# A change to a kernel

A Trainium2 kernel in raw Bass. Each change is traced through the code before it is run; then its result is given, and at the end why.

## The inputs

From the reference program:

~~~python
D_MODEL = 1024
BATCH = 1
SEQ = 128
DEPTH = 2
DEC_BATCH = 1
DEC_SEQ = 256
PAST_LEN = 128
GRID_W = 64
CONV_DIM = 256
CONV_WIDTH = 3
NA_HEADS = 4
NA_HEAD_DIM = 64
NA_DIM = NA_HEADS * NA_HEAD_DIM
NA_WIN_ROWS = 8
NA_WIN_COLS = 16
ML_HEADS = 4
ML_HEAD_DIM = 128
ML_DIM = ML_HEADS * ML_HEAD_DIM
ML_CHUNK = 64
N_DIRS = 2
N_GROUPS = 4
EXPERTS_PER_GROUP = 4
N_EXPERTS = N_GROUPS * EXPERTS_PER_GROUP
TOP_K = 2
EXPERT_FF = 512
ROPE_BASE = 10000.0
ATTN_BLOCK = 128
EPS = 1e-6
N_MOD = 6
SPLIT_POINTS = (CONV_DIM, 2 * CONV_DIM, 3 * CONV_DIM,
                3 * CONV_DIM + NA_DIM, 3 * CONV_DIM + 2 * NA_DIM, 3 * CONV_DIM + 3 * NA_DIM,
                3 * CONV_DIM + 3 * NA_DIM + ML_DIM, 3 * CONV_DIM + 3 * NA_DIM + 2 * ML_DIM,
                3 * CONV_DIM + 3 * NA_DIM + 3 * ML_DIM, 3 * CONV_DIM + 3 * NA_DIM + 4 * ML_DIM)
IN_COLS = 3 * CONV_DIM + 3 * NA_DIM + 4 * ML_DIM + 2 * N_DIRS * ML_HEADS
MIX_DIM = CONV_DIM + NA_DIM + ML_DIM
~~~

The reference program's inputs, by name, type and shape:

~~~text
x_prompt: float32 [1, 128, 1024]
x_sample: float32 [1, 256, 1024]
cache_k: float32 [1, 2, 128, 4, 64]
cache_v: float32 [1, 2, 128, 4, 64]
state_C: float32 [1, 2, 2, 4, 128, 128]
state_n: float32 [1, 2, 2, 4, 128]
state_m: float32 [1, 2, 2, 4]
c: float32 [1, 1024]
c_ctx: float32 [1024]
w_mod: float32 [2, 1024, 6144]
b_mod: float32 [2, 6144]
ln1_g: float32 [2, 1024]
w_in: float32 [2, 1024, 3600]
conv_w: float32 [2, 3, 256]
na_rpb: float32 [2, 4, 15, 31]
ml_gate_b: float32 [2, 2, 2, 4]
ml_norm_g: float32 [2, 512]
w_out: float32 [2, 1024, 1024]
ln2_g: float32 [2, 1024]
w_rg: float32 [2, 1024, 4]
b_rg: float32 [2, 4]
w_re: float32 [2, 1024, 16]
b_re: float32 [2, 16]
w_gate: float32 [2, 16, 1024, 512]
w_up: float32 [2, 16, 1024, 512]
w_down: float32 [2, 16, 512, 1024]
final_g: float32 [1024]
~~~

## The kernel

This version passes the check below. Parts that the changes do not touch are left out, as marked.

~~~python
from contextlib import ExitStack
import numpy as np
import concourse.bass as bass
from concourse import mybir
ALU = mybir.AluOpType
ACT = mybir.ActivationFunctionType
F32 = mybir.dt.float32
F32R = mybir.dt.float32r
I32 = mybir.dt.int32
AX = mybir.AxisListType
P = 128
BIG = 2.0 ** 100
# ... lines 13 to 19 left out
PAIRS = 8
# ... lines 21 to 24 left out
C_IDENT, C_MEAN = 0, P
# ... lines 26 to 46 left out
def mixing_steps(layer):
# ... lines 48 to 76 left out
    for i in reversed([i for i, step in enumerate(steps) if step[0] == "mod" and step[2] % 4 == 3]):
        steps.insert(i + 2, ("mod_turn", *steps[i][1:]))
    return steps
def constant_table():
# ... lines 81 to 93 left out
    for half in range(2):
        tok = half * P + i
        pos = np.stack([tok // GRID_W, tok % GRID_W], -1).astype(np.float32)
        ang = (pos[:, :, None] * inv).astype(np.float32).reshape(P, 2 * nf)
        t[:, C_ROPE + half * P:C_ROPE + half * P + 64] = np.cos(ang)
        t[:, C_ROPE + half * P + 64:C_ROPE + (half + 1) * P] = np.sin(ang)
# ... lines 100 to 113 left out
class Banks:
    def __init__(self, full, drained):
        self.full, self.drained = full, drained
        self.at, self.used = {}, [0] * BANKS
    def place(self, name, bank):
        assert name not in self.at
        self.at[name] = (bank, self.used[bank])
        self.used[bank] += 1
    def wait_free(self, pe, name):
        bank, n = self.at[name]
        if n > 0:
            pe.wait_ge(self.drained[bank], n)
    def wait_full(self, eng, name):
        bank, n = self.at[name]
        eng.wait_ge(self.full[bank], n + 1)
    def wait_drained(self, eng, name):
        bank, n = self.at[name]
# ... lines 131 to 136 stand in the diff
        for name in names:
            bk.place(name, over[turn[0] % len(over)])
            turn[0] += 1
    def mod(which, c):
        if c % 4 == 0:
            bk.place(("mod", which, c // 4), 5)
        if c % 4 == 3:
            bk.place(("modT", which, c // 4), 5)
# ... lines 145 to 151 left out
    for kind, *args in mixing_steps(layer):
# ... lines 153 to 174 left out
        elif kind == "context_values":
            bk.place(("o", 0), 6)
            bk.place(("o", 1), 7)
# ... lines 178 to 181 left out
    spread(*[("wo", m) for m in range(EARLY_OUT)], *[("hT", h) for h in range(4)],
           *[("wo", m) for m in range(EARLY_OUT, 8)], ("ss", 1))
    spread("lgT", "lg", *[("h2", i) for i in range(6)], "rank")
    for x in range(4):
        bk.place(("gA", x), (6, 7, 0, 1)[x])
# ... lines 187 to 208 stand in the diff
LOOP_ACT = {"lxg": 1, "silu": 2, "lselT": 3, "laT": 4, "ly": 5}
LOOP_DVE = {name: n + 1 for n, name in enumerate(["lgu"] + [("lback", m) for m in BACK_ORDER])}
LOOP_BANK = {"lxg": 0, "lgu": 2, "lselT": 1, "laT": 3, "ly": 6,
             **{("lback", m): (7, 0, 3, 1)[n % 4] for n, m in enumerate(BACK_ORDER)}}
PAIR_CHUNKS = [("G", 0, 0), ("G", 1, 0), ("U", 0, 0), ("U", 1, 0), ("G", 0, 1), ("G", 1, 1), ("U", 0, 1), ("U", 1, 1),
               ("D", 0, 0), ("D", 1, 0), ("D", 0, 1), ("D", 1, 1)]
LOOP_CHUNKS = [("G", 0), ("U", 0), ("G", 1), ("U", 1), ("D", 0), ("D", 1)]
STATIC = PAIRS * len(PAIR_CHUNKS)
BEFORE_JOB = (JOB_AFTER + 1) * len(PAIR_CHUNKS)
# ... lines 218 to 225 stand in the diff
def interleaved(k, run):
    first = k // run * run * P + k % run
    return slice(first, first + (P - 1) * run + 1, run)
def stream_loads(layer):
    loads, mods_read = [], [0]
# ... lines 231 to 249 left out
SHARED_BY_LAYERS = ("hnorm_ready", "y_high_ready", "gate_slot_ready", "h2_high_ready", "wgp_ready", "fabs_ready", "fexp_ready", "rope_ready", "rowsin_ready",
# ... lines 251 to 254 left out
class Layer:
    def __init__(self, sem, number, ring_loaded, chunk_loaded, shared):
        self.number = number
        self.first = number == 0
        def s(name):
            return sem(f"{name}_{number}")
        self.bk = Banks([s(f"full{b}") for b in range(BANKS)], [s(f"drained{b}") for b in range(BANKS)])
# ... lines 262 to 265 left out
        self.index = {name: i for i, (name, _) in enumerate(self.loads)}
        self.mod_read = s("mod_read")
        self.chunk_loaded = chunk_loaded
        self.first_half_read = s("first_half_read")
        self.loop_loaded = [s(f"loop_loaded{i}") for i in range(len(LOOP_CHUNKS))]
        self.loop_full = s("loop_full")
# ... lines 272 to 275 left out
        self.gate_slot_ready = shared["gate_slot_ready"]
# ... lines 277 to 314 left out
    def wait_load_read(self, eng, i):
        last = self.loads[i][1]
        if isinstance(last, int):
            eng.wait_ge(self.mod_read, last)
        else:
            self.bk.wait_full(eng, last)
    def wait_chunk_loaded(self, eng, n):
        slot = slot_of(n)
        before = self.number * sum(slot_of(i) == slot for i in range(STATIC))
        eng.wait_ge(self.chunk_loaded[slot], 16 * (before + sum(slot_of(i) == slot for i in range(n + 1))))
    def wait_chunk_read(self, eng, n):
        j, i = divmod(n, len(PAIR_CHUNKS))
        which, s, upper = PAIR_CHUNKS[i]
        if not upper:
            eng.wait_ge(self.first_half_read, 6 * j + (i + 1 if which != "D" else i - 3))
        else:
            self.bk.wait_full(eng, ("y", j, 1) if which == "D" else (which, j))
    def wait_loop_full(self, eng, name, job):
        eng.wait_ge(self.loop_full, job * len(LOOP_FULL) + LOOP_FULL[name])
    def wait_loop_act(self, eng, name, job):
        eng.wait_ge(self.loop_act, job * len(LOOP_ACT) + LOOP_ACT[name])
    def wait_loop_dve(self, eng, name, job):
        eng.wait_ge(self.loop_dve, job * len(LOOP_DVE) + LOOP_DVE[name])
    def wait_loop_chunk_read(self, eng, i, job):
        self.wait_loop_full(eng, "ly" if LOOP_CHUNKS[i][0] == "D" else "lgu", job)
    def wait_loop_chunk_loaded(self, eng, i, job):
        eng.wait_ge(self.loop_loaded[i], job * 16 + 16)
def build(nc, a, o):
    D, FF, NT, TILES, DEPTH = 1024, 512, 384, 3, 2
    KT = D // P
# ... lines 345 to 347 left out
    with ExitStack() as ctx:
        place = {}
# ... lines 350 to 357 left out
        layers = [Layer(sem, n, ring_loaded, chunk_loaded, shared) for n in range(DEPTH)]
# ... lines 359 to 401 left out
        ident = cst[:, C_IDENT:C_IDENT + P]
# ... lines 403 to 407 left out
        S = arena[:, 1024:2048].rearrange("p (b n) -> p b n", b=2)
# ... lines 409 to 417 left out
        sel = arena[:, 4096:5632].rearrange("p (t n) -> p t n", t=3)
        aT = arena[:, 5632:6144]
        sg = arena[:, 6144:6656]
        hidden = hT[:].rearrange("p k n -> p (k n)")
        act_in = hidden[:, 2048:2560]
# ... lines 423 to 436 left out
        sel_r = over("sel_r", "arena", 4096, [P, 3, 512])
# ... lines 438 to 443 left out
        selT = over("selT", "hT", 2560, [P, NT])
# ... lines 445 to 460 left out
        gates_split = over("gates_split", "route", 0, [P, 3, 32])
# ... lines 462 to 468 left out
        extra, upto, before, shift = (piece(16) for _ in range(4))
# ... lines 470 to 500 left out
        def half(h):
# ... lines 502 to 504 left out
        def _(sp):
            sp.dma_start(cst[:, 0:C_FIRST], a["constants"][:, 0:C_FIRST]).then_inc(const_loaded, 16)
            for first, n, src in (
# ... lines 508 to 511 left out
                sp.dma_start(vrow[first:first + n], src).then_inc(vecs_loaded, 16)
# ... lines 513 to 515 left out
            for first, src in ((V_C, a["c_ctx"]), (V_C + 8, a["c"][0]), (V_FINAL, a["final_g"])):
                sp.dma_start(vrow[first:first + 8, 0, :], src.rearrange("(r n) -> r n", n=P)).then_inc(vecs_loaded, 16)
            sp.dma_start(xrow[:, 0, :], a["x_prompt"][0]).then_inc(x_loaded, 16)
            sp.dma_start(xrow[:, 1:3, :], a["x_sample"][0].rearrange("(t p) d -> p t d", p=P)).then_inc(x_loaded, 16)
            for ly in layers:
# ... lines 521 to 524 left out
                def buffer_free(i):
# ... lines 526 to 532 left out
                    last = layers[ly.number - 1]
                    in_ring = {0: (8, 9), 1: (1, 2), 2: (4, 5), 3: (6, 7)}[i]
                    last.wait_chunk_read(sp, max(n for n in range(STATIC) if slot_of(n) in in_ring))
# ... lines 536 to 549 left out
                def first_free(n):
# ... lines 551 to 564 left out
                    elif n == 13:
                        if not ly.first:
                            last = layers[ly.number - 1]
                            last.wait_chunk_read(sp, max(n for n in range(STATIC) if slot_of(n) == 13))
# ... lines 569 to 619 left out
        def _(pool):
            def small_loads(ly):
# ... lines 622 to 641 left out
                if not ly.first:
                    for slot in (11, 12):
                        layers[d - 1].wait_chunk_read(pool, max(n for n in range(STATIC) if slot_of(n) == slot))
# ... lines 645 to 656 left out
            pool.wait_ge(windows_written, 16 * 8 * DEPTH)
            pool.dma_start(relb[:], bias_windows[0]).then_inc(layers[0].relb_loaded, 16)
            for ly in layers:
# ... lines 660 to 687 left out
                if d + 1 < DEPTH:
                    pool.wait_ge(ly.jobs_ready, ly.number + 1)
                    small_loads(layers[d + 1])
                    pool.dma_start(relb[:], bias_windows[d + 1]).then_inc(layers[d + 1].relb_loaded, 16)
# ... lines 692 to 697 left out
        def _(pe):
# ... lines 699 to 704 left out
            for ly in layers:
                bk = ly.bk
                def begin(name):
                    bk.wait_free(pe, name)
                    return ps[bk.bank(name)]
                def done(mm, name):
                    mm.then_inc(bk.full[bk.bank(name)], 1)
# ... lines 712 to 905 left out
                def out_part(m, ks):
                    ly.wait_loaded(pe, ("out", m // 4))
                    w = ring[:, ly.buffer(("out", m // 4)), :].rearrange("p (k n) -> p k n", k=KT)
                    for k in ks:
                        mm = pe.matmul(ps[bk.bank(("wo", m))][:, 0:NT], w[:, k, (m % 4) * P:(m % 4 + 1) * P],
# ... lines 911 to 916 left out
                for m in range(EARLY_OUT):
                    begin(("wo", m))
                    out_part(m, range(4))
                for h in range(4):
                    pe.wait_ge(ly.hnorm_ready, 4 * ly.number + h + 1)
                    p = begin(("hT", h))
                    for t in range(TILES):
                        mm = pe.transpose(p[:, t * P:(t + 1) * P], hsum[:, t, h * P:(h + 1) * P], ident)
                    done(mm, ("hT", h))
                for h in range(4):
                    bk.wait_drained(pe, ("hT", h))
                for m in range(KT):
                    if m >= EARLY_OUT:
                        begin(("wo", m))
                    done(out_part(m, range(4 if m < EARLY_OUT else 0, KT)), ("wo", m))
                sum_squares(1)
                p = begin("lgT")
# ... lines 934 to 937 left out
                done(mm, "lgT")
                bk.wait_drained(pe, "lgT")
                p = begin("lg")
                for t in range(TILES):
                    mm = pe.transpose(p[:, t * 20:(t + 1) * 20], lgT[:, t * P:(t + 1) * P], ident[0:20, 0:20])
                done(mm, "lg")
                for i in range(6):
                    upper, t = i // 3, i % 3
                    p = begin(("h2", i))
                    for n in range(4):
                        mm = pe.transpose(p[:, n * P:(n + 1) * P], hT[:, upper * 4 + n, t * P:(t + 1) * P], ident)
                    done(mm, ("h2", i))
                p = begin("rank")
# ... lines 951 to 953 left out
                def ranks(first, count, left, t, start, stop):
                    return pe.matmul(p[:, 16 * first:16 * (first + count)].rearrange("p (n e) -> p n e", n=count), left,
# ... lines 956 to 962 left out
                done(ranks(3, 1, ones, 2, False, True), "rank")
# ... lines 964 to 971 left out
                for x in range(4):
# ... lines 973 to 975 left out
                    p = begin(("gA", x))
# ... lines 977 to 979 left out
                    done(gather(p, [sel_r[:, t, 0:256] for t in range(TILES)], [2 * x, 2 * x + 1]), ("gA", x))
                def chunk(n):
                    ly.wait_chunk_loaded(pe, n)
                    kt = 2 if PAIR_CHUNKS[n % len(PAIR_CHUNKS)][0] == "D" else 4
# ... lines 984 to 994 stand in the diff
                         ("back", j, m))
                def job_chunk(i):
                    ly.wait_loop_chunk_loaded(pe, i, 0)
# ... lines 998 to 1008 stand in the diff
                            w = [job_chunk(2 * (k // 4) + s) for s in range(2)]
# ... lines 1010 to 1030 stand in the diff
                            w = job_chunk(4 + f // 2)
                        for s in range(2):
                            mm = pe.matmul(p[64 * s:64 * s + 64, :], aT[:, f * P:f * P + 64],
                                           w[:, f % 2, s * 512:(s + 1) * 512], start=(f == 0), stop=(f == 3))
                    mm.then_inc(ly.loop_full, 1)
                def job_scatter(n):
# ... lines 1037 to 1047 stand in the diff
                              ).then_inc(ly.loop_full, 1)
                def overflow_jobs(count):
                    for name in (("G", LOOP_AFTER), ("U", LOOP_AFTER), ("aT", LOOP_AFTER), ("selT", LOOP_AFTER)):
                        bk.wait_drained(pe, name)
                    ly.wait_loop_dve(pe, ("lback", BACK_ORDER[-1]), 0)
                    with pe.Fori(1, count) as job:
# ... lines 1054 to 1057 left out
                        p = ps[LOOP_BANK["lxg"]]
                        gather(p, [loop_sel[:, t, 0:64] for t in range(TILES)], list(range(KT))
                               ).then_inc(ly.loop_full, 1)
                        ly.wait_loop_act(pe, "lxg", job)
                        p = ps[LOOP_BANK["lgu"]]
# ... lines 1063 to 1068 left out
                        mm.then_inc(ly.loop_full, 1)
                        p = ps[LOOP_BANK["lselT"]]
                        for t in range(TILES):
                            mm = pe.transpose(p[:, t * P:(t + 1) * P], loop_selw[:, t, :], ident)
                        mm.then_inc(ly.loop_full, 1)
                        ly.wait_loop_dve(pe, "lgu", job)
                        p = ps[LOOP_BANK["laT"]]
                        for f in range(4):
                            mm = pe.transpose(p[:, f * P:(f + 1) * P], act_in[:, interleaved(f, 2)], ident)
                        mm.then_inc(ly.loop_full, 1)
                        ly.wait_loop_act(pe, "laT", job)
                        p = ps[LOOP_BANK["ly"]]
                        for f in range(4):
                            if f % 2 == 0:
                                w = loop_chunk(4 + f // 2)
                            for s in range(2):
                                mm = pe.matmul(p[64 * s:64 * s + 64, :], aT[:, f * P:f * P + 64],
                                               w[:, f % 2, s * 512:(s + 1) * 512], start=(f == 0), stop=(f == 3))
                        mm.then_inc(ly.loop_full, 1)
                        ly.wait_loop_act(pe, "ly", job)
                        for n, m in enumerate(BACK_ORDER):
                            if n >= 4:
                                ly.wait_loop_dve(pe, ("lback", BACK_ORDER[n - 4]), job)
                            rows_of = slice(64 * (m // 4), 64 * (m // 4) + 64)
                            pe.matmul(ps[LOOP_BANK["lback", m]][:, 0:NT].rearrange("p (b n) -> p b n", b=6),
                                      loop_y[rows_of, m % 4, :], loop_selT[rows_of], start=True, stop=True
                                      ).then_inc(ly.loop_full, 1)
                        ly.wait_loop_dve(pe, ("lback", BACK_ORDER[-1]), job)
                for j in range(PAIRS):
                    if j == LOOP_AFTER + 1:
                        with pe.If(count > 1):
                            overflow_jobs(count)
# ... lines 1101 to 1106 stand in the diff
                            bk.wait_drained(pe, ("gB", j // 2 - 1, x))
                    for k in range(KT):
                        if j == 0 and k % 2 == 0:
                            bk.wait_drained(pe, ("gA", k // 2))
                        if k % 4 == 0:
                            w = [chunk(first + 4 * (k // 4) + i) for i in range(4)]
                        for i in range(4):
                            which, s = "GGUU"[i], i % 2
                            mm = pe.matmul(out[which][64 * s:64 * s + 64, :], xg[:, k, cols[s]], w[i][:, k % 4, :],
                                           start=(k == 0), stop=(k == KT - 1))
                            if k == 3:
# ... lines 1118 to 1147 stand in the diff
                        for x in range(4):
                            p = begin(("gB", part, x))
                            cols_of = slice(256 * ((part + 1) % 2), 256 * ((part + 1) % 2) + 256)
# ... lines 1151 to 1170 stand in the diff
                    if k % 2:
                        pe.wait_ge(fin_scaled, k // 2 + 1)
                    else:
                        pe.wait_ge(fin_scaled_act, k // 2 + 1)
                    for t in range(TILES):
# ... lines 1176 to 1185 stand in the diff
            pe.wait_ge(fin_summed, KT - 2)
            for t in range(TILES):
                pe.matmul(ps[6][:, t:t + 1], mixT[:, 0, t * P:(t + 1) * P], mean[:, 0:1], start=(t == 0), stop=False,
                          skip_group_check=True)
            pe.wait_ge(fin_sq, KT)
# ... lines 1191 to 1196 left out
        def _(act):
# ... lines 1198 to 1208 left out
            for ly in layers:
                bk, L = ly.bk, ly.number
                def drain(name, ins):
                    ins.then_inc(bk.drained[bk.bank(name)], 1)
                def full_of(name):
                    bk.wait_full(act, name)
                    return ps[bk.bank(name)]
                def norm(n):
                    for k in range(KT):
                        if n == 1:
                            bk.wait_drained(act, ("wo", k))
                        elif not ly.first:
                            layers[L - 1].bk.wait_drained(act, ("back", PAIRS - 1, k))
                        act.activation(squares[n][:, k, :], xT[:, k, :], ACT.Square).then_inc(ly.squares_ready, 1)
                    p = full_of(("ss", n))
                    drain(("ss", n), act.activation(std[:], p[:, 0:NT], ACT.Sqrt, bias=eps))
# ... lines 1225 to 1242 left out
                def by_token(what, t):
                    p = full_of((what, t))
                    if what == "kvp" and not ly.first:
                        act.wait_ge(layers[L - 1].kv_stored, 16 * 2)
                    if what == "mq":
                        ins = act.copy(zqk[:, t, 0:512], p[:, :])
                    elif what == "mk":
                        if t == 0:
                            act.copy(kctx[:], p[:, :])
                        ins = act.copy(zqk[:, t, 512:1024], p[:, :])
                    elif what == "mv":
                        ins = act.copy(vaug[:, t, :, 0:P], p[:, :].rearrange("p (h d) -> p h d", h=4))
                    elif what == "mo":
                        ins = act.copy(sigo[:, t, :], p[:, :])
                    elif what == "kvp":
                        ins = act.copy(kvp[:], p[:, :])
                    else:
                        ins = act.copy(nv[:, t - 1], p[:, 0:256])
                    drain((what, t), ins)
                    if (what, t) == ("mk", 0):
                        gates_end()
                def by_feature(i):
# ... lines 1265 to 1267 left out
                    if i == 4 and not ly.first:
                        act.wait_ge(pads_ready, 1)
                    if i < 2:
                        ins = act.copy(cb[:, i, :], p[:, 0:NT])
                    elif i < 6:
                        act.copy(upad[:, i - 4, 1:129], p[:, 0:P])
# ... lines 1274 to 1278 left out
                    drain(("fm", i), ins)
                def gate_columns():
                    p = full_of("rowsA")
                    drain("rowsA", act.copy(tokg[:, 0:6, :], p[:, 0:384].rearrange("p (n r) -> p n r", n=6)))
                    p = full_of("rowsB")
                    drain("rowsB", act.copy(tokg[:, 6:9, :], p[:, 0:192].rearrange("p (n r) -> p n r", n=3)))
                def old_keys():
                    p = full_of("old_keys")
                    drain("old_keys", act.copy(kct[:], p[:, 0:256].rearrange("p (n r) -> p n r", n=2)))
                def turn(i):
                    p = full_of(("turn", i))
                    drain(("turn", i), act.copy(zqk[:, :, i * P:(i + 1) * P], p[:, 0:NT].rearrange("p (t n) -> p t n", t=3)))
# ... lines 1291 to 1298 left out
                def context_turn():
                    p = full_of("pTc")
                    drain("pTc", act.copy(pctx, p[:, :]))
                def turn_probs(n):
                    p = full_of(("pT", n))
                    drain(("pT", n), act.copy(pT[:, n % 2, :], p[:, 0:NT]))
                def values(n):
                    if n % 4 == 3:
                        p = full_of(("o", n // 4))
                        drain(("o", n // 4), act.copy(mixT[:, 2 + n // 4, :], p[:, 0:NT]))
                def decay(dh):
# ... lines 1310 to 1317 left out
                    drain(("mu", dh), ins)
# ... lines 1319 to 1324 left out
                    drain(("int", dh), ins)
                def read(dh):
                    p = full_of(("C", dh))
                    drain(("C", dh), act.copy(cnew[:, dh, :], p[:, 0:129]))
# ... lines 1329 to 1343 left out
                for h in range(4):
                    p = full_of(("hT", h))
                    drain(("hT", h), act.copy(mixT[:, 4 + h, :], p[:, 0:NT]))
                norm(1)
                p = full_of("lgT")
                drain("lgT", act.copy(lgT, p[0:20, 0:NT]))
                for i in range(6):
                    p = full_of(("h2", i))
                    act.copy(h2_high[:, i % 3, (i // 3) * 512:(i // 3 + 1) * 512], p[:, :]).then_inc(ly.h2_high_ready, 1)
                act.wait_ge(ly.rexp_in, ly.number + 1)
                act.activation(r_exp, r_exp, ACT.Exp).then_inc(ly.rexp_ready, 1)
                for x in range(4):
                    p = full_of(("gA", x))
                    drain(("gA", x), act.copy(xg[:, 2 * x:2 * x + 2, 0:256], p[:, :].rearrange("p (k n) -> p k n", k=2)))
                act.wait_ge(ly.jobs_ready, ly.number + 1)
                def job_full_of(name):
                    ly.wait_loop_full(act, name, 0)
                    return ps[JOB_BANK[name]]
                def job_gather():
                    p = job_full_of("lxg")
                    act.copy(xg[:, :, 0:64], p[:, :].rearrange("p (k n) -> p k n", k=KT)).then_inc(ly.loop_act, 1)
                def job_products():
                    p = job_full_of("lgu")
                    act.activation(sg[64:128, :], p[0:64, :], ACT.Silu).then_inc(ly.loop_act, 1)
                    p = job_full_of("lselT")
                    act.copy(loop_selT, p[:, 0:NT].rearrange("p (b n) -> p b n", b=6)).then_inc(ly.loop_act, 1)
                    p = job_full_of("laT")
                    act.copy(aT, p[:, :]).then_inc(ly.loop_act, 1)
                    p = job_full_of("ly")
                    act.copy(loop_y, p[:, :].rearrange("p (m n) -> p m n", m=4)).then_inc(ly.loop_act, 1)
                count = act.value_load(jobs[0:1, 0:1], min_val=1, max_val=OVERFLOW)
                def overflow_jobs():
                    with act.Fori(1, count) as job:
# ... lines 1377 to 1379 left out
                        p = loop_full_of("lxg")
                        act.copy(xg[:, :, 0:64], p[:, :].rearrange("p (k n) -> p k n", k=KT)).then_inc(ly.loop_act, 1)
                        p = loop_full_of("lgu")
                        act.activation(sg[64:128, :], p[0:64, :], ACT.Silu).then_inc(ly.loop_act, 1)
                        p = loop_full_of("lselT")
                        act.copy(loop_selT, p[:, 0:NT].rearrange("p (b n) -> p b n", b=6)).then_inc(ly.loop_act, 1)
                        p = loop_full_of("laT")
                        act.copy(aT, p[:, :]).then_inc(ly.loop_act, 1)
                        p = loop_full_of("ly")
                        act.copy(loop_y, p[:, :].rearrange("p (m n) -> p m n", m=4)).then_inc(ly.loop_act, 1)
                for j in range(PAIRS):
                    if j == LOOP_AFTER + 1:
                        with act.If(count > 1):
# ... lines 1393 to 1402 stand in the diff
                            p = full_of(("gB", part, x))
                            cols_of = slice(256 * ((part + 1) % 2), 256 * ((part + 1) % 2) + 256)
                            drain(("gB", part, x), act.copy(xg[:, 2 * x:2 * x + 2, cols_of],
                                                            p[:, :].rearrange("p (k n) -> p k n", k=2)))
                    if j == JOB_AFTER:
                        job_gather()
                    act.wait_ge(ly.gate_slot_ready, 16 * ly.number + 2 * j + 2)
# ... lines 1410 to 1413 left out
                    if j == JOB_AFTER:
                        job_products()
            for k in range(KT):
                layers[-1].bk.wait_drained(act, ("back", PAIRS - 1, k))
# ... lines 1418 to 1429 left out
        def _(dve):
# ... lines 1431 to 1444 left out
            for ly in layers:
                bk, L = ly.bk, ly.number
                def drain(name, ins):
                    ins.then_inc(bk.drained[bk.bank(name)], 1)
                def full_of(name):
                    bk.wait_full(dve, name)
                    return ps[bk.bank(name)]
                def wide(x, n):
                    return x[:, :, None].broadcast_to((P, x.shape[1], n))
                def mod(which, c):
# ... lines 1455 to 1458 left out
                    drain(("mod", which, q), dve.tensor_copy(modrow[:], p[:, :]))
                def mod_turn(which, c):
                    q = c // 4
                    p = full_of(("modT", which, q))
                    drain(("modT", which, q), dve.tensor_tensor(
# ... lines 1464 to 1502 left out
                def gates():
                    p = full_of("gates")
                    dve.tensor_scalar(rows[:, 0, :], p[64:128, 0:NT], gbias[64:128, :], None, ALU.add)
                    drain("gates", dve.tensor_scalar(rows[:, 1, :], p[0:64, 0:NT], gbias[0:64, :], None, ALU.add))
# ... lines 1507 to 1522 left out
                    if not ly.first:
                        dve.wait_ge(layers[L - 1].stored, 16 * 4)
# ... lines 1525 to 1550 left out
                def by_feature(i):
# ... lines 1552 to 1557 left out
                    drain(("fm", i), dve.tensor_tensor(upad[:, c, 130:386], upad[:, c, 130:386], p[:, P:NT], ALU.mult))
# ... lines 1559 to 1572 left out
                def context_scores():
                    for odd in range(2):
# ... lines 1575 to 1578 left out
                        drain(("sp", odd), dve.tensor_tensor(pc4[:, odd::2], pair, wide(most, P), ALU.subtract))
                    bk.wait_drained(dve, ("sp", 0))
                    bk.wait_drained(dve, ("sp", 1))
                    dve.sem_inc(ly.pmax_ready, 1)
                def scores(n):
# ... lines 1584 to 1590 left out
                    drain(("scores", n), dve.tensor_copy(ploc[:, n % 2, 256:384], p[:, 256:384]))
# ... lines 1592 to 1618 left out
                def decay(dh):
# ... lines 1620 to 1629 left out
                    dve.sem_inc(bk.drained[bk.bank(("kq", dh))], 1)
                def read(dh):
# ... lines 1632 to 1635 left out
                    drain(("num", dh), dve.tensor_tensor(total[:, b, 1:3, :], inter[:, b, 1:3, :],
# ... lines 1637 to 1657 left out
                if ly.first:
                    for d in range(DEPTH):
                        p = full_of(("vec", d))
                        n = V_ROWS if d == 0 else V_C
                        drain(("vec", d), dve.tensor_copy(vT[:, d, 0:n], p[:, 0:n]))
                    bk.wait_drained(dve, ("vec", 0))
                    bk.wait_drained(dve, ("vec", 1))
                    dve.sem_inc(vT_ready, 1)
                if not ly.first:
                    layers[L - 1].bk.wait_full(dve, ("y", PAIRS - 1, 1))
# ... lines 1668 to 1710 left out
                def residual(name, gate0, m, p):
                    drain(name, add_gated(gate0, m, p))
# ... lines 1713 to 1721 left out
                drain("lg", dve.tensor_tensor(logits, p[:, 0:60].rearrange("p (t n) -> p t n", t=3),
# ... lines 1723 to 1749 left out
                dve.sem_inc(ly.rexp_in, 1)
                def h2_rest(upper):
                    for i in range(3 * upper, 3 * upper + 3):
# ... lines 1753 to 1755 left out
                        drain(("h2", i), dve.tensor_tensor(h2_low[:, i % 3, of_half], p[:, :],
# ... lines 1757 to 1766 left out
                select(sel_r[:, :, 0:256], 0, 4).then_inc(ly.sel_ready, 1)
                h2_rest(1)
                drain("rank", dve.tensor_copy(rank_s, p[:, 0:64]))
# ... lines 1770 to 1805 left out
                link(dve.tensor_copy(gates_split[:, :, 0:16], picked))
                dve.tensor_tensor(gates_split[:, :, 16:32], picked, gates_split[:, :, 0:16].bitcast(F32), ALU.subtract)
                link(dve.tensor_copy(jobs[:, 0:14], jobs_f))
                dve.sem_inc(ly.jobs_ready, 1)
                select(sel_r[:, :, 256:512], 4, 4).then_inc(ly.sel_ready, 1)
                def loop_select(after):
                    iota = cst[:, C_IOTA:C_IOTA + P]
                    for t in range(TILES):
                        ins = dve.tensor_scalar(loop_hit[:, t, :], iota, slot1[:, t:t + 1], None, ALU.is_equal)
                    after(ins)
                    for t in range(TILES):
                        dve.tensor_scalar(loop_selw[:, t, :], loop_hit[:, t, :], weight1[:, t:t + 1], None, ALU.mult)
                        ins = dve.scalar_tensor_tensor(loop_sel[:, t, :], iota, slot2[:, t:t + 1], loop_hit[:, t, :],
                                                       ALU.is_equal, ALU.add)
                    after(ins)
                    for t in range(TILES):
                        ins = dve.tensor_scalar(loop_hit[:, t, :], iota, slot2[:, t:t + 1], None, ALU.is_equal)
                    after(ins)
                    for t in range(TILES):
                        ins = dve.scalar_tensor_tensor(loop_selw[:, t, :], loop_hit[:, t, :], weight2[:, t:t + 1],
                                                       loop_selw[:, t, :], ALU.mult, ALU.add)
                    after(ins)
                    dve.tensor_scalar(slot1, slot1, -64.0, None, ALU.add)
                    after(dve.tensor_scalar(slot2, slot2, -64.0, None, ALU.add))
                    dve.sem_inc(ly.loop_sel_ready, 1)
                def overflow_jobs():
                    with dve.Fori(1, count) as job:
# ... lines 1833 to 1841 left out
                        loop_select(step)
                        p = loop_full_of("lgu")
                        ly.wait_loop_act(dve, "silu", job)
                        dve.tensor_tensor(act_in[0:64, :], p[64:128, :], sg[64:128, :], ALU.mult).then_inc(ly.loop_dve, 1)
                        for m in BACK_ORDER:
                            add_gated(40, m, loop_full_of(("lback", m))).then_inc(ly.loop_dve, 1)
                count = dve.value_load(jobs[0:1, 0:1], min_val=1, max_val=OVERFLOW)
                def job_full_of(name):
                    ly.wait_loop_full(dve, name, 0)
                    return ps[JOB_BANK[name]]
                def add_back(after, m):
                    if after == "job":
                        m = BACK_ORDER[m]
                        add_gated(40, m, job_full_of(("lback", m))).then_inc(ly.loop_dve, 1)
                    else:
                        residual(("back", after, m), 40, m, full_of(("back", after, m)))
                def scale_out(k):
                    bk.wait_drained(dve, ("back", PAIRS - 1, k))
                    dve.tensor_scalar(fin_scaled_rows[:, k, :], xT[:, k, :], vT[:, 0, V_FINAL + k:V_FINAL + k + 1],
                                      None, ALU.mult).then_inc(fin_scaled, 1)
                for j in range(PAIRS + 1):
                    if j == LOOP_AFTER + 1:
                        with dve.If(count > 1):
# ... lines 1865 to 1900 stand in the diff
                        dve.wait_ge(ly.y_high_ready, 16 * ly.number + 2 * j + y + 1)
# ... lines 1902 to 1907 stand in the diff
            dve.reciprocal(small[:, 40:43], small[:, 40:43]).then_inc(fin_root, 1)
            dve.wait_ge(fin_root, 2)
            dve.wait_ge(fin_turned, KT // 2)
            for t in range(TILES):
# ... lines 1912 to 1932 left out
~~~

## The check

Each version is built for the chip and then run in the instruction-level simulator with its race detector on. The run must end, and the outputs must be finite and agree with the reference within bounds. A version can fail by a data race, a semaphore race, a deadlock, NaN or inf, wrong values, a read of memory that it has not written, or a refusal by the build. The simulator fills memory that was never written with NaN and refuses most reads of bytes that still belong to an earlier tile.

## Change 1, to the kernel above

~~~diff
--- before.py
+++ after.py
@@ -131,6 +131,8 @@
         eng.wait_ge(self.drained[bank], n + 1)
     def bank(self, name):
         return self.at[name][0]
+def back_bank(j, m):
+    return (GATHER_BACK_BANKS if j in GATHER_AFTER else BACK_BANKS)[m]
 def place_products(bk, layer):
     turn = [0]
     def spread(*names, over=(0, 1, 2, 3, 4, 6, 7)):
@@ -187,22 +189,30 @@
     for j in range(PAIRS):
         bk.place(("G", j), 2)
         bk.place(("U", j), 3)
-        if j > 0:
-            for m in range(8):
-                bk.place(("back", j - 1, m), BACK_BANKS[m % len(BACK_BANKS)])
         bk.place(("selT", j), 0)
-        bk.place(("gs", j), 4)
+        for m in range(4) if j > 0 and j != JOB_AFTER + 1 else ():
+            bk.place(("back", j - 1, m), back_bank(j, m))
+        bk.place(("aT", j), 1)
+        for m in range(4, 8) if j > 0 and j != JOB_AFTER + 1 else ():
+            bk.place(("back", j - 1, m), back_bank(j, m))
         for x in range(4) if j in GATHER_AFTER else ():
             bk.place(("gB", GATHER_AFTER.index(j), x), 6 + x % 2)
-        bk.place(("aT", j), 1)
         bk.place(("y", j, 0), 4)
+        if j == PAIRS - 1:
+            for m in range(4):
+                bk.place(("back", j, m), LAST_BANKS[m])
         bk.place(("y", j, 1), 5)
-    for m in range(8):
-        bk.place(("back", PAIRS - 1, m), 6 + m % 2)
+        if j == JOB_AFTER:
+            for m in range(8):
+                bk.place(("back", j, m), JOB_BACK_BANKS[m])
+    for m in range(4, 8):
+        bk.place(("back", PAIRS - 1, m), LAST_BANKS[m])
 GATHER_AFTER = (0, 3, 4)
 BACK_ORDER = (0, 4, 1, 5, 2, 6, 3, 7)
-BACK_BANKS = (6, 7, 4, 5)
-BACK_GROUPS = {2: range(0, 4), 5: range(4, 8)}
+BACK_BANKS = (4, 5, 6, 7, 2, 3, 6, 1)
+GATHER_BACK_BANKS = (4, 5, 6, 7, 2, 3, 1, 5)
+JOB_BACK_BANKS = (4, 5, 6, 7, 2, 0, 6, 1)
+LAST_BANKS = (6, 7, 1, 3, 6, 7, 6, 7)
 JOB_AFTER = 1
 LOOP_AFTER = 2
 LOOP_FULL = {name: n + 1 for n, name in enumerate(["lxg", "lgu", "lselT", "laT", "ly"] + [("lback", m) for m in BACK_ORDER])}
@@ -218,8 +228,8 @@
 BEFORE_LOOP = (LOOP_AFTER + 1) * len(PAIR_CHUNKS)
 JOB_SLOTS = tuple((BEFORE_JOB + i) % SLOTS for i in range(len(LOOP_CHUNKS)))
 LOOP_SLOTS = tuple((BEFORE_LOOP + len(LOOP_CHUNKS) + i) % SLOTS for i in range(len(LOOP_CHUNKS)))
-JOB_BANK = {"lxg": 3, "lgu": 2, "lselT": 0, "laT": 1, "ly": 5,
-            **{("lback", m): BACK_BANKS[n % len(BACK_BANKS)] for n, m in enumerate(BACK_ORDER)}}
+JOB_BANK = {"lxg": 0, "lgu": 2, "lselT": 3, "laT": 1, "ly": 5,
+            **{("lback", m): BACK_BANKS[n] for n, m in enumerate(BACK_ORDER)}}
 def slot_of(n):
     return (n if n < BEFORE_JOB else n + len(LOOP_CHUNKS)) % SLOTS
 FEATURE_RUN = 2
@@ -984,11 +994,10 @@
                     return slots[slot_of(n)].rearrange("p (k n) -> p k n", k=kt)
                 def scatter(j, m):
                     if m == 0:
-                        if j == JOB_AFTER + 1:
-                            ly.wait_loop_dve(pe, ("lback", BACK_ORDER[-1]), 0)
                         bk.wait_drained(pe, ("y", j, 0))
+                        bk.wait_drained(pe, ("selT", j))
+                    if m == 4:
                         bk.wait_drained(pe, ("y", j, 1))
-                        bk.wait_drained(pe, ("selT", j))
                     p = begin(("back", j, m))
                     pe.matmul(p[:, 0:NT], y_high[:, m * P:(m + 1) * P], selT[:], start=True, stop=False)
                     done(pe.matmul(p[:, 0:NT], y_low[:, m * P:(m + 1) * P], selT[:], start=False, stop=True),
@@ -998,11 +1007,12 @@
                     return slots[JOB_SLOTS[i]].rearrange("p (k n) -> p k n", k=4 if i < 4 else 2)
                 def job_gather():
                     pe.wait_ge(ly.loop_sel_ready, 1)
+                    bk.wait_drained(pe, ("selT", JOB_AFTER))
                     gather(ps[JOB_BANK["lxg"]], [loop_sel[:, t, 0:64] for t in range(TILES)], list(range(KT))
                            ).then_inc(ly.loop_full, 1)
                 def job_products():
                     ly.wait_loop_act(pe, "lxg", 0)
-                    bk.wait_drained(pe, ("G", JOB_AFTER))
+                    bk.wait_drained(pe, ("back", JOB_AFTER - 1, 7))
                     p = ps[JOB_BANK["lgu"]]
                     for k in range(KT):
                         if k % 4 == 0:
@@ -1010,21 +1020,22 @@
                         for s in range(2):
                             mm = pe.matmul(p[64 * s:64 * s + 64, :], xg[:, k, 0:64], w[s][:, k % 4, :],
                                            start=(k == 0), stop=(k == KT - 1))
-                        if k == KT - 1:
-                            mm.then_inc(ly.loop_full, 1)
-                        for m in BACK_GROUPS.get(k, ()):
-                            scatter(JOB_AFTER, m)
+                    mm.then_inc(ly.loop_full, 1)
                     p = ps[JOB_BANK["lselT"]]
                     for t in range(TILES):
                         mm = pe.transpose(p[:, t * P:(t + 1) * P], loop_selw[:, t, :], ident)
                     mm.then_inc(ly.loop_full, 1)
+                    for m in range(4):
+                        scatter(JOB_AFTER, m)
                     ly.wait_loop_dve(pe, "lgu", 0)
                     p = ps[JOB_BANK["laT"]]
                     for f in range(4):
                         mm = pe.transpose(p[:, f * P:(f + 1) * P], act_in[:, interleaved(f, 2)], ident)
                     mm.then_inc(ly.loop_full, 1)
                     ly.wait_loop_act(pe, "laT", 0)
-                    bk.wait_drained(pe, ("back", JOB_AFTER, 7))
+                    for m in range(4, 8):
+                        scatter(JOB_AFTER, m)
+                    bk.wait_drained(pe, ("back", JOB_AFTER, 1))
                     p = ps[JOB_BANK["ly"]]
                     for f in range(4):
                         if f % 2 == 0:
@@ -1037,11 +1048,15 @@
                     m = BACK_ORDER[n]
                     if n == 0:
                         ly.wait_loop_act(pe, "ly", 0)
-                    depth = len(BACK_BANKS)
-                    if n < depth:
                         bk.wait_drained(pe, ("back", JOB_AFTER, KT - 1))
-                    else:
-                        ly.wait_loop_dve(pe, ("lback", BACK_ORDER[n - depth]), 0)
+                    if n == 4:
+                        bk.wait_drained(pe, ("G", JOB_AFTER + 1))
+                    if n == 5:
+                        bk.wait_drained(pe, ("U", JOB_AFTER + 1))
+                    if n == 6:
+                        ly.wait_loop_dve(pe, ("lback", BACK_ORDER[2]), 0)
+                    if n == 7:
+                        bk.wait_drained(pe, ("aT", JOB_AFTER + 1))
                     rows_of = slice(64 * (m // 4), 64 * (m // 4) + 64)
                     pe.matmul(ps[JOB_BANK["lback", m]][:, 0:NT].rearrange("p (b n) -> p b n", b=6),
                               loop_y[rows_of, m % 4, :], loop_selT[rows_of], start=True, stop=True
@@ -1101,6 +1116,8 @@
                     first = j * len(PAIR_CHUNKS)
                     cols = [slice(P * (j % 4) + 64 * s, P * (j % 4) + 64 * s + 64) for s in range(2)]
                     pair_cols = slice(P * (j % 4), P * (j % 4 + 1))
+                    if j == JOB_AFTER + 2:
+                        ly.wait_loop_dve(pe, ("lback", BACK_ORDER[-1]), 0)
                     out = {which: begin((which, j)) for which in "GU"}
                     if j in (2, 4, 6):
                         for x in range(4):
@@ -1118,30 +1135,31 @@
                                 mm.then_inc(ly.first_half_read, 1)
                             if k == KT - 1 and s == 1:
                                 done(mm, (which, j))
-                        for m in BACK_GROUPS.get(k, ()) if j > 0 else ():
+                    def back(half):
+                        for m in range(4 * half, 4 * half + 4) if j > 0 else ():
                             if j == JOB_AFTER + 1:
                                 job_scatter(m)
                             else:
                                 scatter(j - 1, m)
-                    if j == JOB_AFTER + 1:
-                        ly.wait_loop_dve(pe, ("lback", BACK_ORDER[-1]), 0)
                     p = begin(("selT", j))
+                    if j > 0:
+                        pe.wait_ge(ly.gate_slot_ready, 16 * ly.number + 2 * j)
                     for t in range(TILES):
-                        mm = pe.transpose(p[:, t * P:(t + 1) * P], sel[:, t, pair_cols], ident)
-                    done(mm, ("selT", j))
-                    p = begin(("gs", j))
+                        pe.transpose(p[:, t * P:(t + 1) * P], sel[:, t, pair_cols], ident)
                     if j == 0:
                         pe.wait_ge(ly.jobs_ready, ly.number + 1)
                         count = pe.value_load(jobs[0:1, 0:1], min_val=1, max_val=OVERFLOW)
                     for t in range(TILES):
-                        mm = pe.matmul(p[:, 0:32], sel_r[:, t, pair_cols], gates_split[:, t, :],
+                        mm = pe.matmul(p[:, NT:NT + 32], sel_r[:, t, pair_cols], gates_split[:, t, :],
                                        start=(t == 0), stop=(t == 2))
-                    done(mm, ("gs", j))
+                    done(mm, ("selT", j))
+                    back(0)
                     bk.wait_drained(pe, ("U", j))
                     p = begin(("aT", j))
                     for f in range(4):
                         mm = pe.transpose(p[:, f * P:(f + 1) * P], act_in[:, interleaved(f, 2)], ident)
                     done(mm, ("aT", j))
+                    back(1)
                     if j in GATHER_AFTER:
                         part = GATHER_AFTER.index(j)
                         pe.wait_ge(ly.sel_ready, part + 2)
@@ -1151,20 +1169,33 @@
                             done(gather(p, [sel_r[:, t, cols_of] for t in range(TILES)],
                                         [2 * x, 2 * x + 1]), ("gB", part, x))
                     bk.wait_drained(pe, ("aT", j))
+                    if j == JOB_AFTER + 1:
+                        ly.wait_loop_dve(pe, ("lback", BACK_ORDER[1]), 0)
                     out = [begin(("y", j, y)) for y in range(2)]
-                    for f in range(4):
-                        if j == JOB_AFTER and f == 2:
-                            job_gather()
-                        if f % 2 == 0:
-                            w = [chunk(first + 8 + f + s) for s in range(2)]
-                        for y in range(2):
-                            for s in range(2):
-                                mm = pe.matmul(out[y][64 * s:64 * s + 64, :], aT[:, f * P + 64 * s:f * P + 64 * s + 64],
-                                               w[s][:, f % 2, y * 512:(y + 1) * 512], start=(f == 0), stop=(f == 3))
-                                if f == 1 and y == 1:
-                                    mm.then_inc(ly.first_half_read, 1)
-                                if f == 3 and s == 1:
-                                    done(mm, ("y", j, y))
+                    def down(f, y):
+                        w = [chunk(first + 8 + f // 2 * 2 + s) for s in range(2)]
+                        for s in range(2):
+                            mm = pe.matmul(out[y][64 * s:64 * s + 64, :], aT[:, f * P + 64 * s:f * P + 64 * s + 64],
+                                           w[s][:, f % 2, y * 512:(y + 1) * 512], start=(f == 0), stop=(f == 3))
+                            if f == 1 and y == 1:
+                                mm.then_inc(ly.first_half_read, 1)
+                            if f == 3 and s == 1:
+                                done(mm, ("y", j, y))
+                    if j < PAIRS - 1:
+                        for f in range(4):
+                            if j == JOB_AFTER and f == 2:
+                                job_gather()
+                            for y in range(2):
+                                down(f, y)
+                    else:
+                        for f in range(4):
+                            down(f, 0)
+                        down(0, 1)
+                        down(1, 1)
+                        for m in range(4):
+                            scatter(j, m)
+                        down(2, 1)
+                        down(3, 1)
                     if j == JOB_AFTER:
                         job_products()
                 def turn_out(k):
@@ -1176,10 +1207,11 @@
                         mm = pe.transpose(ps[2 * t + k // 4][:, (k % 4) * P:(k % 4 + 1) * P],
                                           fin_scaled_rows[:, k, t * P:(t + 1) * P], ident)
                     mm.then_inc(fin_turned, 1)
-                for m in range(KT):
+                for m in range(4, KT):
                     scatter(PAIRS - 1, m)
-                    if m >= 4 and ly.number == DEPTH - 1:
+                    if ly.number == DEPTH - 1:
                         turn_out(m - 4)
+            layers[-1].bk.wait_drained(pe, ("back", PAIRS - 1, 3))
             for k in range(4, KT - 1):
                 turn_out(k)
             layers[-1].bk.wait_drained(pe, ("back", PAIRS - 1, 6))
@@ -1393,10 +1425,12 @@
                             overflow_jobs()
                     p = full_of(("G", j))
                     drain(("G", j), act.activation(sg, p[:, :], ACT.Silu))
+                    p = full_of(("aT", j))
+                    drain(("aT", j), act.copy(aT, p[:, :]))
+                    if j > 0 and j != JOB_AFTER + 1:
+                        bk.wait_full(act, ("back", j - 1, 7))
                     p = full_of(("selT", j))
                     drain(("selT", j), act.copy(selT[:], p[:, 0:NT]))
-                    p = full_of(("aT", j))
-                    drain(("aT", j), act.copy(aT, p[:, :]))
                     if j in GATHER_AFTER:
                         part = GATHER_AFTER.index(j)
                         for x in range(4):
@@ -1865,36 +1899,38 @@
                             overflow_jobs()
                         select(sel_r[:, :, 0:256], 8, 4).then_inc(ly.sel_ready, 1)
                     if j == JOB_AFTER + 1:
-                        for m in range(8):
-                            add_back(j - 1, m)
                         p = job_full_of("lgu")
                         ly.wait_loop_act(dve, "silu", 0)
                         dve.tensor_tensor(act_in[0:64, :], p[64:128, :], sg[64:128, :], ALU.mult).then_inc(ly.loop_dve, 1)
+                        for m in range(8):
+                            add_back(j - 1, m)
                     last = "job" if j == JOB_AFTER + 1 else j - 1
-                    for m in range(KT if j > 0 else 0):
-                        add_back(last, m)
-                        if j == PAIRS and ly.number == DEPTH - 1 and m in (2, 4, 6):
-                            scale_out(m - 1)
-                    if j < PAIRS:
-                        p = full_of(("U", j))
-                        bk.wait_drained(dve, ("G", j))
-                        drain(("U", j), dve.tensor_tensor(act_in, p[:, :], sg, ALU.mult))
                     if j == PAIRS:
+                        for m in range(4, KT):
+                            add_back(last, m)
+                            if ly.number == DEPTH - 1 and m in (4, 6):
+                                scale_out(m - 1)
                         if ly.number == DEPTH - 1:
                             scale_out(7)
                         break
-                    p = full_of(("gs", j))
+                    p = full_of(("U", j))
+                    bk.wait_drained(dve, ("G", j))
+                    drain(("U", j), dve.tensor_tensor(act_in, p[:, :], sg, ALU.mult))
+                    p = full_of(("selT", j))
                     for s in range(2):
                         half_rows = slice(64 * s, 64 * s + 64)
-                        both = p[half_rows, 0:32].rearrange("p (b e) -> p b e", b=2)[:, :, 2 * j + s]
+                        both = p[half_rows, NT:NT + 32].rearrange("p (b e) -> p b e", b=2)[:, :, 2 * j + s]
                         ins = dve.tensor_reduce(gate_slot[half_rows, :], both, AX.X, ALU.add)
                         ins.then_inc(ly.gate_slot_ready, 1)
                     dve.wait_ge(ly.gate_slot_ready, 16 * ly.number + 2 * j + 2)
-                    dve.sem_inc(bk.drained[bk.bank(("gs", j))], 1)
+                    for m in range(4 if j > 0 else 0):
+                        add_back(last, m)
+                    if j == JOB_AFTER:
+                        loop_select(link)
+                    for m in range(4, KT if j > 0 else 4):
+                        add_back(last, m)
                     if j == 3:
                         select(sel_r[:, :, 256:512], 12, 4).then_inc(ly.sel_ready, 1)
-                    if j == JOB_AFTER:
-                        loop_select(link)
                     for y in range(2):
                         p = full_of(("y", j, y))
                         of_half = slice(y * 512, y * 512 + 512)
@@ -1902,6 +1938,10 @@
                         drain(("y", j, y), dve.scalar_tensor_tensor(y_low[:, of_half], p[:, :], gate_slot,
                                                                     y_high[:, of_half].bitcast(F32), ALU.mult,
                                                                     ALU.subtract))
+                        for m in range(4 if (j, y) == (PAIRS - 1, 0) else 0):
+                            add_back(j, m)
+                            if ly.number == DEPTH - 1 and m == 2:
+                                scale_out(1)
                 for m in range(KT):
                     bk.wait_drained(dve, ("back", PAIRS - 1, m))
             dve.wait_ge(fin_root, 1)
~~~

### Trace

1. Hunks in order.
- `back_bank(j, m)` is new and picks a bank for `back`.
- `place_products`: `gs` is gone; `back(j-1, 0..3)` is placed after `selT`, and `4..7` after `aT`. `back(1, *)` moves to the end of j=1, and `back(7, 0..3)` sits between `y0` and `y1`.
- The bank tables change, and `BACK_GROUPS` goes.
- `JOB_BANK`: `lxg` 0, `lselT` 3, and `lback` uses all eight entries.
- PE `scatter`: the `y(j,1)` wait moves to m=4.
- `job_gather`, `job_products` and `job_scatter` get new waits and a new order.
- PE pair loop: `back(0)`, `back(1)`, gates into bank 0 columns 384:416, `down(f, y)`, and a split j=7.
- PE tail: `range(4, KT)` and a new wait on `back(7,3)`.
- ACT: `aT` before `selT`, plus a wait on full `back(j-1,7)`.
- DVE: U and gates before the adds, `loop_select` in mid-adds, early adds at j=7.

2. Do placement order and `begin` order agree in each bank?
- j=1: G 2, U 3, selT 0, back(0,0..3) 4,5,6,7, aT 1, back(0,4..7) 2,3,6,1, y 4,5. PE issues G, U, selT, `back(0)`, aT, `back(1)`, y, which is the same order per bank.
- Gather j=3: back(2,*) uses 4,5,6,7,2,3,1,5, then gB 6,7,6,7, then y 4,5. Bank 1 has aT then m=6; bank 5 has m=1, m=7, y1. PE agrees.
- j=7: back(7,0..3) uses 6,7,1,3 and y1 uses 5. PE begins y1 before those scatters, but bank 5 is not among theirs. The last four use 6,7,6,7.
- For back(1,*), j=1 places it after y1 and j=2 skips it, so each name is placed once. The counts agree.

3. Job banks are not counted, so each use needs its own wait.
- `lxg` in bank 0 follows selT(1). ACT's read is closed by `bk.wait_drained(pe, ("selT", JOB_AFTER))`. DVE's gate reads precede `loop_select`, so `loop_sel_ready` covers them.
- `lgu` bank 2, `lselT` bank 3 and `laT` bank 1 follow back(0,4), (0,5) and (0,7). The wait on `("back", JOB_AFTER - 1, 7)` covers all three, since DVE adds in order.
- back(1,4) in bank 2 follows `lgu`. PE has waited for loop_dve 1, which itself follows silu.
- back(1,5) in bank 0 follows `lxg`, whose loop_act wait was passed. back(1,7) in bank 1 follows the `laT` wait.
- `ly` in bank 5 needs y(1,1) and back(1,1) gone. The scatter's `begin` and the added wait on back(1,1) supply both.

4. j=2, `job_scatter`. n=0 waits for loop_act `ly` and back(1,7) drained, which frees banks 4,5,6,7.
- n=4 uses bank 2 after G(2); n=5 uses bank 3 after U(2).
- n=6 uses bank 6 after lback n=2; n=7 uses bank 1 after aT(2).
- y(2,*) in banks 4,5 waits for lback n=1, and DVE order gives n=0 too.
- U(2) in bank 3 overwrites `lselT`, which ACT read before `laT`, and that wait was passed.
- At j=3 the wait on the last lback comes before G and U begin. The later, counted users are covered.

5. Can it deadlock?
- In an ordinary pair, ACT waits for back(j-1,7) before copying selT(j). PE's back(j-1,*) needs selT(j-1) copied, not selT(j). The bank 1 scatter needs aT(j) drained, and ACT drains aT before that wait. This closes.
- At j=1 DVE does U, gates, adds 0..3, `loop_select`, adds 4..7. PE reaches `job_gather` after all those scatters.
- At j=2 DVE takes `lgu` before the adds. PE needs exactly that before `laT`, and scatters 4..7 come after.
- At j=7 scatter 0..3 needs y(7,0) drained. DVE drains it before waiting for back(7,0), and ACT's half of y0 does not need y1.
No cycle appears.

6. SBUF reuse.
- selT(j) overwrites what scatter(j-1,·) reads: closed by `bk.wait_full(act, ("back", j - 1, 7))`. For j=2, aT(2) is full only after PE finished scatter(1,7).
- Scatter(7,0..3) reads y columns 0:512, while y(7,1) writes 512:1024, so they are disjoint.
- `gate_slot` is rewritten in j+1 after DVE has waited for both `y_high_ready` values of j, so ACT's uses are finished.
- `select(..., 12, 4)` at j=3 follows full selT(3), which now also covers the gate matmuls.

7. Bank 0 has two readers: ACT `act.copy(selT[:], p[:, 0:NT])` and DVE `tensor_reduce` at 384:416. Only ACT drains.
- PE's next write follows DVE through `pe.wait_ge(ly.gate_slot_ready, 16 * ly.number + 2 * j)`. At j=2 the value is 16L+4, the four increments of pairs 0 and 1.
- Are the two reads ordered against each other? For j=1 and j=5..7, back(j-1,6) waits for back(j-1,2) drained, which DVE does after the gates; ACT waits for back(j-1,7). For j=3,4, m=7 waits for m=1. Ordered.
- For j=0 and j=2 ACT has no such wait. aT full implies U drained, yet the DVE gate reads come after U, so no semaphore orders them. The Trainium skill's PSUM page counts a simultaneous ScalarE read and VectorE read of one bank and quadrant as a collision.
- By timing, the two short reduces start as soon as U ends. ACT first needs four PE transposes and a 512-column copy. Actual overlap is unlikely, and neither read changes data. This stays open as a possible bank conflict only.

8. Is the gate matmul legal beside the transposes? Columns 384:416 fit the 512-column bank. `start=(t == 0)` clears bits, not data, and the transposed columns are never accumulated again. Both readers wait for full after the last matmul.

9. Last pair and tail.
- `down` for y=0 runs f 0..3, then y=1 runs f 0,1, then the scatters, then f 2,3. `first_half_read` still rises twice; upper chunks are released by full y(7,1).
- `turn_out(0..3)` uses banks 0,2,4, free by then. `turn_out(4..)` uses 1,3,5: bank 3 by the new wait on back(7,3), bank 1 by DVE order, bank 5 by scatter m=4.
- Next layer: back(7,6) waited for back(7,4) drained, so banks 1 and 3 are empty.
- `scale_out` still runs for 1,3,5,7. `scale_out(1)` now runs while PE reads `aT` and the D chunks. The placement of `fin_scaled_rows` is left out, so nothing printed shows an overlap.

10. Weighing. Bank counts, job waits, selT reuse and the tail all close. Two doubts remain: the unordered ACT and DVE reads of bank 0 at j=0 and j=2, and the early `scale_out(1)`. The first would show as a bank conflict if the detector counts unordered reads. The riskiest new access that closes is the PE rewrite of bank 0 after DVE's gate read, closed by the `gate_slot_ready` wait. The forecast is a pass, with a race as the main alternative.

Verdict before the run: it passes the check (chance of passing: 66 in 100).

### Result

The version failed with a data race.

~~~text
PsumBankConflict: PSUM bank conflict (core 0): Activation READ(ps0) and the earlier DVE READ(ps0) both use PSUM bank 0, partitions 0-31, and nothing orders them: the earlier instruction is DVE instruction #378 and engine Activation is only synchronized with DVE instructions through #377.
Prior Instruction I-8127 : DVE TensorReduce wait:S[full0_0]>=23 out=[dt.float32@route_set+198:[[320, 64], [1, 1]]] in=[dt.float32@ps0_set+384:[[512, 64], [16, 2]]] op=AluOpType.add axis=AxisListType.X  update:S[gate_slot_ready]++1
Current Instruction I-6718 : ACT TensorCopy wait:S[full0_0]>=23 out=[dt.float32r@selT_57_set:[[384, 128], [1, 384]]] in=[dt.float32@ps0_set:[[512, 128], [1, 384]]]  update:S[drained0_0]++1
~~~

## Trying a fix

Step 7 left this open. The earlier DVE TensorReduce #378 reads ps0 at 384, the current Activation TensorCopy reads ps0 into selT, and Activation is ordered with DVE only through #377. Both wait on full0_0 alone, so ACT needs the gate_slot_ready wait before its copy.

~~~diff
--- before.py
+++ after.py
@@ -1430,4 +1430,5 @@
                     if j > 0 and j != JOB_AFTER + 1:
                         bk.wait_full(act, ("back", j - 1, 7))
+                    act.wait_ge(ly.gate_slot_ready, 16 * ly.number + 2 * j + 2)
                     p = full_of(("selT", j))
                     drain(("selT", j), act.copy(selT[:], p[:, 0:NT]))
~~~

Count 16 * ly.number + 2 * j + 2 is reached by both reduces of pair j, so the copy of selT follows both reads in every pair. No cycle appears: the reduces need U(j), the drained G(j) and full selT(j), none of which needs the copy. ACT's later identical wait stays harmless, and the next increments follow y_high_ready. What remains is a fault hidden behind this one, such as the early scale_out(1) over left-out placements, so a pass is likely but not certain. Chance of passing: 77 in 100.

The patched version failed with a data race.

~~~text
RaceCondition: Single-core race (core 0)
WRITE(route) without proper synchronization with prior op READ(route) which is DVE instruction #381, but this WRITE is only synchronized with DVE instructions through #379.
Prior Instruction I-8151 : DVE TensorScalarPtr wait:S[y_high_ready]>=2 out=[dt.float32r@y_low_56_set+512:[[1024, 128], [1, 512]]] in=[dt.float32@ps5_set:[[512, 128], [1, 512]], dt.float32@route_set+198:[[320, 128], [1, 1]], dt.float32@y_high_55_set+512:[[1024, 128], [1, 512]]] op0=AluOpType.mult reverse0=False op1=AluOpType.subtract reverse1=False apply_transpose=False is_tensor_scalar_addr=False is_scalar_tensor_tensor=True is_tensor_tensor_scan=False negate_second_output=False  update:S[drained5_0]++1
[cut]
~~~

### A second try, on top of the first

The bank 0 conflict is gone and a second fault it hid now shows. Prior DVE #381 is the y(0,1) scalar_tensor_tensor, which reads gate_slot at route_set+198 and increments drained5_0. The writer is cut; only the reduces of the next pair are printed as writing gate_slot, so it is likely DVE's own reduce at j=1, ordered only through #379, the last reduce of j=0. Before the change the eight adds came first, and full back(0,m) carried PE's wait for y(0,1) drained. The change put the reduces ahead of them; full U(1) and selT(1) carry no such wait, and y_high_ready covers only ACT's reads. The repair must wait for y(j-1,1) drained before the reduces. In-order DVE then covers y(j-1,0) too.

~~~diff
--- before.py
+++ after.py
@@ -1919,4 +1919,6 @@
                     drain(("U", j), dve.tensor_tensor(act_in, p[:, :], sg, ALU.mult))
                     p = full_of(("selT", j))
+                    if j > 0:
+                        bk.wait_drained(dve, ("y", j - 1, 1))
                     for s in range(2):
                         half_rows = slice(64 * s, 64 * s + 64)
~~~

The wait makes DVE see its read of gate_slot finished before either reduce rewrites it, in every pair after the first. It cannot deadlock: DVE issued that instruction one pair earlier. At j=2 bank 5's count already includes back(1,1), but PE's begin ordered that increment after the counted one, so no semaphore race arises. The remaining risk is another reuse that the old order of adds covered, chiefly scale_out(1) over left-out placements. A pass is likelier than not. Chance of passing: 75 in 100.

The patched version passed the check.

The run confirms both waits together, on the simulator and not on a chip. The patch removes the bank conflict and the race that the first try uncovered. The ACT wait adds an order only in pairs 0 and 2; in the other pairs the two reads were already ordered. The DVE wait makes the reduces wait for completion of the previous pair's y reads. On one in-order engine the multiply for U stands between the last such read and the first reduce, so no run here shows that a chip would meet this second fault, and this wait may serve only the check. At j=2 the added DVE wait is redundant, since `add_back(j - 1, m)` already runs before those reduces. No other place to mend shows. The named writer stayed a reading of a cut message, which the pass supports.

## Why change 1 failed

By the Trainium skill's PSUM page, two engines on one bank and quadrant at once collide, reads included, whatever the columns. In the kernel before the change, `gs` had bank 4, and ACT alone read bank 0 while it held selT.

The second fault has its own rule: the check does not take DVE's program order as an order between a read of `gate_slot` and a later rewrite of it. A wait or an explicit drain must show that the read has finished. The adds that stood before the gate reads used to supply that, and the change moved them behind.

A chip would raise status 1004 and could return wrong data if the two bank 0 reads overlapped. Here ACT first waits for four transposes and copies aT, so overlap looks unlikely but nothing excludes it (not run).

The trace in hindsight. Step 7 found the exact pair and then discounted it: "Actual overlap is unlikely, and neither read changes data. This stays open as a possible bank conflict only." The second clause does not help: by the Trainium skill's PSUM page, colliding ScalarE and VectorE reads mostly return wrong data and raise the error, even at disjoint columns. The first clause weighed timing, while the check asks for an ordering edge.

Step 10 carried the error on with "if the detector counts unordered reads", although the rule that step 7 had itself cited counts a read against a read. The printed code had already settled it: `if j > 0 and j != JOB_AFTER + 1:` exempts pairs 0 and 2, and full aT reaches back only to U. That missing edge should have fixed the forecast. The recount in step 7 for pairs 1 and 3 to 7 holds.

Step 6 closed ACT's uses of `gate_slot` and left DVE's own out. The patched version needed a wait for those too, as the first try's run showed.

To carry over. When a change packs two results into one PSUM bank and different engines read them in the same quadrant, look in every iteration, the exempted ones included, for a semaphore edge between the two readers. Disjoint columns, read-only access and favourable timing do not replace that edge. When it also moves a write ahead of waits that used to precede it, list every earlier reader of those bytes, the writing engine's own reads included.
